# A change to a kernel

A Trainium2 kernel in Tile for eight cores. Each change is traced through the code before it is run; then its result is given, and at the end why.

## The inputs

From the reference program:

~~~python
D_MODEL = 1024
BATCH = 1
SEQ = 1024
DEPTH = 1
N_META = 16
EPS = 1e-6
D_FF = 2816
CHUNK = 64
A_DK = 128
A_DV = 128
A_HEADS = D_MODEL // A_DV
A_CONV = 4
A_WK = A_HEADS * A_DK
A_WV = A_HEADS * A_DV
B_N = 64
B_HEADS = D_MODEL // B_N
B_W = B_HEADS * B_N
W_LORA = 64
AA_LORA = 64
G_LORA = 160
B_GN_EPS = B_N * 1e-5
B_COLS = 3 * B_W + W_LORA + AA_LORA + G_LORA
IN_SIZES = (A_WK, A_WK, A_WV, A_WV, A_HEADS, A_HEADS, B_COLS, D_MODEL, D_MODEL)
IN_TOTAL = sum(IN_SIZES)
kernel_name = "meta_macaron_deltanet_rwkv7_hybrid"
~~~

The reference program's inputs, by name, type and shape, before any split over the cores:

~~~text
x: bfloat16 [1, 1024, 1024]
meta_tokens: bfloat16 [16, 1024]
ffn1_norm: bfloat16 [1, 1024]
ffn1_w_gu: bfloat16 [1, 1024, 5632]
ffn1_w_down: bfloat16 [1, 2816, 1024]
mix_norm: bfloat16 [1, 1024]
w_in: bfloat16 [1, 1024, 9520]
a_conv_w: bfloat16 [1, 4, 3072]
a_log_rate: bfloat16 [1, 8]
a_dt_bias: bfloat16 [1, 8]
a_out_norm: bfloat16 [1, 128]
b_shift_mu: bfloat16 [1, 3360]
b_w0: bfloat16 [1, 1024]
b_w_up: bfloat16 [1, 64, 1024]
b_a0: bfloat16 [1, 1024]
b_a_up: bfloat16 [1, 64, 1024]
b_g_up: bfloat16 [1, 160, 1024]
b_k_k: bfloat16 [1, 1024]
b_k_a: bfloat16 [1, 1024]
b_r_k: bfloat16 [1, 16, 64]
b_ln_gain: bfloat16 [1, 1024]
b_ln_bias: bfloat16 [1, 1024]
w_out: bfloat16 [1, 1024, 1024]
ffn2_norm: bfloat16 [1, 1024]
ffn2_w_gu: bfloat16 [1, 1024, 5632]
ffn2_w_down: bfloat16 [1, 2816, 1024]
final_norm: bfloat16 [1024]
~~~

## The kernel

This version passes the check below. Parts that the changes do not touch are left out, as marked.

~~~python
import math
from contextlib import ExitStack
import concourse.bass as bass
from concourse import mybir
from concourse.kernels.custom_comms import mesh
from concourse.libnrt import TRN2_NUM_CORES_PER_NODE as NODE
from concourse.libnrt import PhysicalAddress, get_dma_mask_from_physical, logical_to_physical_core_id
F = mybir.dt.float32
B = mybir.dt.bfloat16
A = mybir.AluOpType
AF = mybir.ActivationFunctionType
G8 = [list(range(8))]
ALL = ("core_a", "core_b", "hbm")
P = 128
S = 1152
NB = 9
# ... lines 17 to 40 left out
def gather_to_first(tc, cc, dsts, srcs):
# ... lines 42 to 45 left out
    for arm in tc.SwitchCoreId([mybir.EngineType.Pool], n=NODE if tabs[0] == tabs[1] else 4 * NODE):
# ... lines 47 to 49 left out
        for dst, src, sem in zip(dsts, srcs, cc.sems):
            cc.remote_dma(dst[:, rank, :], src, remote_sem=sem, pid=pa.pnc, routing_id=pa.rid, dma_engine_mask=mask)
        if rank == 0:
            inc = sum(bin(m).count("1") for _, to, m in tab.values() if to == phys)
            for dst, sem in zip(dsts, cc.sems):
                cc.wait_inc(sem, inc, acquire=[dst[:]])
# ... lines 56 to 58 left out
def pair_send(tc, cc, transfers, sems):
    tabs = [peers(0), peers(1)]
    for arm in tc.SwitchCoreId([mybir.EngineType.Pool], n=NODE if tabs[0] == tabs[1] else 4 * NODE):
        phys, mask = tabs[arm.node_id_4 & 1][arm.pa.phys]
        pa = PhysicalAddress.from_phys(phys)
        for (dst, src), sem in zip(transfers, sems):
            cc.remote_dma(dst, src, remote_sem=sem, pid=pa.pnc, routing_id=pa.rid, dma_engine_mask=mask)
# ... lines 66 to 68 left out
def kernel(tc, ins, outs):
    nc = tc.nc
    V, ACT, PE, PL, SP = nc.vector, nc.scalar, nc.tensor, nc.gpsimd, nc.sync
    with ExitStack() as top:
# ... lines 73 to 77 left out
        def ps(shape, dt=F, name=None):
            cnt[0] += 1
            return psp.tile(shape, dt, name=name or f"ps{cnt[0]}", tag="ps")
        def copy(i, out, in_):
            if i % 2 == 0:
                ACT.activation(out, in_, AF.Copy)
            else:
                V.tensor_copy(out, in_)
# ... lines 86 to 101 left out
        idb = cst.tile([P, P], B, name="idb")
        ones = cst.tile([P, P], B, name="ones")
        bones = cst.tile([P, P], B, name="bones")
# ... lines 105 to 111 left out
        msk = cst.tile([P, 2, P], B, name="msk")
# ... lines 113 to 126 left out
        NR = 30
# ... lines 128 to 130 left out
        def prow_load(key, n, src, w=P):
# ... lines 132 to 147 left out
        PL.dma_start(out=sc2[:, 0:1], in_=ins["a_log_rate"][0:1, 0:1].to_broadcast([P, 1]))
        PL.dma_start(out=sc2[:, 1:2], in_=ins["a_dt_bias"][0:1, 0:1].to_broadcast([P, 1]))
# ... lines 150 to 154 left out
        def col(key, j=0, n=P):
            if key in ("ffn1_norm", "mix_norm", "ffn2_norm"):
                return pcn[0:n, rows[key] + j : rows[key] + j + 1]
            return pc[0:n, rows[key] + j : rows[key] + j + 1]
# ... lines 159 to 163 left out
        def norm_T(pool, src, gkey, n, out):
            sq = pool.tile([P, 8, n], B, name=f"sq{gkey}")
# ... lines 166 to 176 left out
        def norm_split(pool, src, gkey, n, outs_):
            sq = pool.tile([P, 8, n], B, name=f"sq{gkey}")
# ... lines 179 to 228 left out
        with tc.sbuf_pool(name="f1", bufs=1) as f1:
# ... lines 230 to 293 left out
            with tc.collective(replica_groups=G8, shared_outs=[ev[0][:], ev[1][:], evl[:]], sems=3) as cc:
                sent = [(ev[i][:], u2[:, 4 * i : 4 * i + 4, :]) for i in range(2)] + [(evl[:], lo[:])]
                for (dst, src), sem in zip(sent, cc.sems):
                    cc.remote_dma_broadcast_einops(dst, src, remote_sem=sem, repeat="R p k t -> S p R k t")
                for (dst, _), sem in zip(sent, cc.sems):
                    cc.wait_inc(sem, 16, acquire=[dst])
# ... lines 300 to 320 left out
        merged = cst.tile([P, 1024], B, name="merged")
# ... lines 322 to 333 left out
        with tc.sbuf_pool(name="f2", bufs=1, reuse_waits="tile") as f2:
# ... lines 335 to 375 left out
            for t in fall:
                PL.memset(t[:], 0.0)
            with tc.collective(replica_groups=G8, shared_outs=[t[:] for t in fall], sems=2, alternate_barrier_sems=True) as cc:
                for h in range(2):
                    hs = slice(512 * h, 512 * h + 512)
# ... lines 381 to 386 left out
class Sched:
# ... lines 388 to 390 left out
    def __init__(self):
        self.clock = {"PE": 0.0, "V": 0.0, "ACT": 0.0, "PL": 0.0}
# ... lines 393 to 402 left out
    def rel(self, n=1):
        self.banks = sorted(self.banks + [self.dep] * n)
    def done(self, *names):
        for x in names:
            self.ev.setdefault(x, self.dep)
# ... lines 408 to 418 left out
    def run(self, gens):
        live = []
        for g in gens:
            task = K()
            task.gen, task.want, task.ready = g, 0, 0.0
            live.append(task)
        while live:
            ts = [(self.start(t), t) for t in live]
            ok = [x for x, _ in ts if x is not None]
            assert ok, [(t.gen.__name__, t.want) for t in live]
            m = min(ok) + self.SLACK
            at, task = next((x, t) for x, t in ts if x is not None and x <= m)
            if isinstance(task.want, int):
                del self.banks[: task.want]
                ready = task.ready
                if task.want:
                    ready = at
            else:
                ready = at
            self.ready = self.dep = ready
            self.eng = None
            try:
                task.want = next(task.gen)
                task.ready = self.dep + (self.HOP if self.eng else 0.0)
            except StopIteration:
                live.remove(task)
class Timed:
    def __init__(self, eng, name, sc):
        self._eng, self._name, self._sc = eng, name, sc
    def __getattr__(self, op):
        f = getattr(self._eng, op)
        name, sc = self._name, self._sc
        def call(*a, **kw):
            i = f(*a, **kw)
            n = math.prod(a[0].shape[1:])
# ... lines 454 to 457 left out
            elif name == "PL":
# ... lines 459 to 462 left out
                c = 60 + 0.3 * n
            else:
                psum = any("PSUM" in str(getattr(x, "space", "")) for x in a[1:3])
                c = 65 + n * (1.04 if op == "scalar_tensor_tensor" or psum else 0.52 if op != "tensor_scalar" else 0.28)
            sc.note(name, c)
            return i
        return call
def mix(tc, nc, ins, mx, ps, g):
    sc = Sched()
    V, ACT, PE, PL = (Timed(e, n, sc) for e, n in ((nc.vector, "V"), (nc.scalar, "ACT"), (nc.tensor, "PE"), (nc.gpsimd, "PL")))
    SP = nc.sync
    idb, ones, bones, msk, lvm, rst, sel, onf = (g[k] for k in ("idb", "ones", "bones", "msk", "lvm", "rst", "sel", "onf"))
# ... lines 475 to 481 stand in the diff
        if sc.clock["ACT"] <= sc.clock["V"] + 200:
            ACT.activation(out, in_, AF.Copy)
        else:
            V.tensor_copy(out, in_)
    def tb(name, shape=None):
        return mx.tile(shape or [P, S], B, name=name, tag="b", bufs=NBUF_B)
    def tf(name, shape=None, dt=F):
        return mx.tile(shape or [P, S], dt, name=name, tag="f", bufs=NBUF_F)
    def blk(t, b):
        return t[:, 128 * b : 128 * b + 128]
    def d3(t):
        return t[:].rearrange("p (b t) -> p b t", t=P)
    R64 = slice(64, S)
    X_ = slice(128, S)
    cc = [0]
    def evac(out, in_):
        cc[0] += 1
        copy(cc[0], out, in_)
    phases = {"p": [], "s": [], "r": [], "e": [], "q": []}
    before = {"s": "p", "r": "s", "e": "r", "q": "e"}
    def act(ph, *a, **kw):
        i = ACT.activation(*a, **kw)
        if ph in before:
            for o in phases[before[ph]]:
                nosync(i, o)
        later = list(phases)[list(phases).index(ph) + 1 :]
        assert not any(phases[x] for x in later), (ph, later)
        phases[ph].append(i)
        return i
    def zero64(t, n=P):
        PL.memset(t[0:n, 0:64], 0.0)
    def bcast(m, n, k=NB):
        return m.unsqueeze(1).to_broadcast([P, n, P])
    def chunked(t, cols=R64):
        return t[:, cols].rearrange("p (c t) -> p c t", t=64)
    def proj(m0, mn, put):
        for i in range(3):
            yield 1
            p = ps([P, 384], name=f"pj{m0}_{i}")
            for k in range(8):
                lt = win[:, k, m0 : m0 + mn]
                if i < 2:
                    mm = PE.matmul(p[0:mn, :], lt, ev[k // 4][:, 3 * i : 3 * i + 3, k % 4, 0:128], start=(k == 0), stop=(k == 7))
                else:
                    PE.matmul(p[0:mn, 0:256], lt, ev[k // 4][:, 6:8, k % 4, 0:128], start=(k == 0), stop=(k == 7), skip_group_check=True)
                    PE.matmul(p[0:mn, 256:272], lt, ev[k // 4][:, 0:8, k % 4, 128:130], start=False, stop=(k == 7), skip_group_check=True)
# ... lines 528 to 530 left out
            if i < 2:
                put(p[0:mn, :], slice(128 + 384 * i, 512 + 384 * i))
            else:
                put(p[0:mn, 0:256], slice(896, 1152))
                put(p[0:mn, 256:272], slice(112, 128))
            rel()
    def raw(name, m0):
        t = tb(name)
        PL.memset(t[:, 0:112], 0.0)
        def put(src, cols):
            evac(t[:, cols], src)
        yield from proj(m0, P, put)
        return t
    def diag(name, c, n=P):
        d = mx.tile([P, P], B, name=name, tag="dg", bufs=8)
        V.tensor_scalar(d[0:n, 0:n], idb[0:n, 0:n], c, None, A.mult)
        return d
    def rwkv_proj(nm, m, j):
        rw = yield from raw("raw_" + nm, 128 * m)
        d = tb("d_" + nm)
        (V if nm == "bk" else PL).tensor_tensor(d[:, R64], rw[:, 63 : S - 1], rw[:, R64], A.subtract)
        t = tb("s_" + nm)
        zero64(t)
        V.scalar_tensor_tensor(t[:, R64], d[:, R64], col(f"mu{j}"), rw[:, R64], A.mult, A.add)
        setattr(T, "s_" + nm, t)
        done("s_" + nm)
    def conv(nm, j, rw):
        t = tb("s_" + nm)
        zero64(t)
        dgs = [diag(f"cw{nm}_{i}", col(f"cw{j}", i)) for i in range(4)]
        if nm == "av":
# ... lines 562 to 564 left out
        for c0, cn in GR:
            yield 1
            p = ps([P, 384])
            for i in range(4):
                PE.matmul(p[:, 0:cn], dgs[i][:], rw[:, c0 - 3 + i : c0 - 3 + i + cn], start=(i == 0), stop=(i == 3))
            yield 0
            if nm == "av":
                act("e", t[:, c0 : c0 + cn], p[:, 0:cn], AF.Tanh)
                V.scalar_tensor_tensor(t[:, c0 : c0 + cn], t[:, c0 : c0 + cn], 1.0, p[:, 0:cn], A.add, A.mult)
            else:
                act("s", t[:, c0 : c0 + cn], p[:, 0:cn], AF.Silu)
            rel()
        setattr(T, "s_" + nm, t)
        done("s_" + nm)
    def conv_task(nm, j):
        yield ("raw_" + nm,)
        yield from conv(nm, j, getattr(T, "raw_" + nm))
# ... lines 582 to 584 left out
    def proj_stream():
        yield from proj_a("ak", 1)
        yield from rwkv_proj("bk", 5, 1)
        yield from proj_a("aq", 0)
        yield from rwkv_proj("r", 4, 0)
        yield from proj_a("av", 2)
        yield from rwkv_proj("bv", 6, 2)
        done("proj")
    def gate_stream():
        yield ("proj",)
        for nm, m in (("z", 3), ("ga", 7), ("gb", 8)):
            t = tb("raw_" + nm)
            def put(src, cols, t=t):
                if cols.start >= 128:
                    evac(t[:, cols], src)
            yield from proj(128 * m, P, put)
            setattr(T, "raw_" + nm, t)
        T.ret = g["open_right"]()
        done("gates_raw")
# ... lines 604 to 609 left out
    def shift(rw, key, j, dst, n=P):
# ... lines 611 to 613 left out
        for c0, cn in GR:
# ... lines 615 to 622 left out
    def lora():
# ... lines 624 to 626 left out
        beta = tb("beta")
        rl = tf("rl")
        for j in (1, 0):
            for c0, cn in GR:
                cs = slice(c0, c0 + cn)
# ... lines 632 to 641 left out
        T.beta, T.rl = beta, rl
# ... lines 643 to 649 left out
        for c0, cn in GR:
            cs = slice(c0, c0 + cn)
# ... lines 652 to 654 left out
            p2 = ps([P, 384])
# ... lines 656 to 660 left out
        T.tw, T.ta = tw, ta
        done("lora")
        T.raw_g0, T.raw_g1 = raw_g0, raw_g1
    def glora():
        yield ("R",)
        raw_g0, raw_g1 = T.raw_g0, T.raw_g1
        sg0 = tb("sg0")
        yield from shift(raw_g0, "mu3", 1, lambda p, cs: act("e", sg0[:, cs], p, AF.Tanh, scale=0.5))
        sg1 = tb("sg1")
        PL.memset(sg1[:], 0.0)
        yield from shift(raw_g1, "mu5", 0, lambda p, cs: act("e", sg1[0:32, cs], p[0:32, :], AF.Tanh, scale=0.5), 32)
        V.tensor_scalar(sg0[:, R64], sg0[:, R64], 0.5, 0.5, A.mult, A.add)
        V.tensor_scalar(sg1[0:32, R64], sg1[0:32, R64], 0.5, 0.5, A.mult, A.add)
        gate = tb("gate")
        for c0, cn in GR:
            cs = slice(c0, c0 + cn)
            yield 1
            p = ps([P, 384])
            PE.matmul(p[:, 0:cn], lup[:, 1, :], sg0[:, cs], start=True, stop=False)
            PE.matmul(p[:, 0:cn], lup[:, 2, :], sg1[:, cs], start=False, stop=True)
            yield 0
            evac(gate[:, cs], p[:, 0:cn])
            rel()
        T.gate = gate
        done("gate")
    def inv_norm(src, om, eps_col, scale, cols, name, ph="r"):
        sq = tb(name + "_sq")
        ACT.activation(sq[:, cols], src[:, cols], AF.Square)
        out = tb(name + "_r")
        grs = GR if cols.start == 64 else [(128, 512), (640, 512)]
        for c0, cn in grs:
            yield 1
            p = ps([P, 512])
            PE.matmul(p[:, 0:cn], om, sq[:, c0 : c0 + cn], start=True, stop=True)
            yield 0
            act(ph, out[:, c0 : c0 + cn], p[:, 0:cn], AF.Abs_reciprocal_sqrt, bias=eps_col, scale=scale)
            rel()
        return out
    def tail_exp(cum, name, scale):
        d = tf(name + "_d")
        V.tensor_tensor(chunked(d), chunked(cum)[:, :, 63:64].to_broadcast([P, 17, 64]), chunked(cum), A.subtract)
        e = tb(name + "_e")
        act("e", e[:, R64], d[:, R64], AF.Exp, scale=scale)
        return e
    def prod(name, a, b, eng=None):
        t = tb(name)
        zero64(t)
        (eng or V).tensor_tensor(t[:, R64], a[:, R64], b[:, R64], A.mult)
        return t
    G3 = ((0, 3), (3, 3), (6, 3))
    G5 = ((0, 5), (5, 4))
    def transp(src, name):
        t = tb(name, [P, NB, P])
        for b0, bn in G5:
            yield 1
            p = ps([P, 8, P], B)
            for i in range(bn):
                PE.transpose(p[:, i, :], src(b0 + i), idb[:])
            yield 0
            copy(0, t[:, b0 : b0 + bn, :], p[:, 0:bn, :])
            rel()
        return t
    S_ALL = ("lora", "s_ak", "s_aq")
    nr = []
    def norm_done(x):
        nr.append(x)
        done(x)
        if len(nr) == 3:
            done("R")
    def kk_norm():
        yield S_ALL + ("s_bk",)
        kk = tb("kk")
        zero64(kk)
        V.tensor_scalar(kk[:, R64], T.s_bk[:, R64], col("b_k_k"), None, A.mult)
        kr = yield from inv_norm(kk, bones[:], eps6, 1.0, R64, "kk")
        V.tensor_tensor(kk[:, R64], kk[:, R64], kr[:, R64], A.mult)
        T.kk = kk
        norm_done("kk")
    def dk_norm():
        yield S_ALL
        kr = yield from inv_norm(T.s_ak, ones[:], eps6, 1.0, R64, "dk")
        T.kh = prod("kh", T.s_ak, kr)
        T.kb = prod("kb", T.kh, T.beta)
        norm_done("dk")
    def dq_norm():
        yield S_ALL
        qr = yield from inv_norm(T.s_aq, ones[:], eq6, 128.0, R64, "dq")
        T.qh = prod("qh", T.s_aq, qr)
        norm_done("dq")
    def rwkv_ops():
        yield ("lora",)
        tw = T.tw
        V.tensor_scalar(tw[:, R64], tw[:, R64], 1.0, None, A.add)
        H = tf("H")
        V.tensor_tensor_scan(H[:, R64], rst[:, R64], tw[:, R64], 0.0, A.mult, A.add)
        yield ("R",)
        rG = tb("rG")
        rN = tb("rN")
        act("e", rN[:, R64], H[:, R64], AF.Exp, scale=-C0)
        act("e", rG[:, R64], H[:, R64], AF.Exp, scale=C0)
        rk_, kk = T.s_bk, T.kk
        rT = tail_exp(H, "rT", C0)
        rL = mx.tile([P, 18], F, name="rL")
        act("e", rL[:, 1:18], chunked(H)[:, :, 63], AF.Exp, scale=C0)
        T.rL = rL
        ta = T.ta
        k2 = tb("k2")
        V.tensor_scalar(k2[:, R64], ta[:, R64], hw0[:, 2:3], hw0[:, 3:4], A.mult, A.add)
        V.tensor_tensor(k2[:, R64], k2[:, R64], rk_[:, R64], A.mult)
        yield 0
        bn_ = tb("bn_")
        V.tensor_scalar(bn_[:, R64], ta[:, R64], -0.5, -0.5, A.mult, A.add)
        V.tensor_tensor(bn_[:, R64], bn_[:, R64], kk[:, R64], A.mult)
        yield 0
        AR = tf("AR", [P, NB, 2, P], B)
        PL.memset(AR[:, 0, :, 0:64], 0.0)
        rGp = tb("rGp")
        V.tensor_copy(rGp[:, 65:S], rG[:, 64 : S - 1])
        V.memset(chunked(rGp)[:, :, 0:1], 1.0)
        V.tensor_tensor(AR[:, 0, 0, 64:128], kk[:, 64:128], rGp[:, 64:128], A.mult)
        V.tensor_tensor(AR[:, 1:9, 0, :], d3(kk)[:, 1:9, :], d3(rGp)[:, 1:9, :], A.mult)
        Bt = prod("Bt", bn_, rN)
        yield ("s_r",)
        rr = T.s_r
        V.tensor_tensor(AR[:, 0, 1, 64:128], rr[:, 64:128], rG[:, 64:128], A.mult)
        V.tensor_tensor(AR[:, 1:9, 1, :], d3(rr)[:, 1:9, :], d3(rG)[:, 1:9, :], A.mult)
        T.AR, T.Bt = AR, Bt
        done("AR")
        Kt = prod("Kt", k2, rN)
# ... lines 790 to 845 stand in the diff
        Cc = tf("Cc")
        V.tensor_tensor_scan(Cc[:, R64], rst[:, R64], rl[:, R64], 0.0, A.mult, A.add)
        V.memset(Cc[:, 0:64], 0.0)
        yield 0
        yield 1
        pc_ = ps([P, 16])
        for b in range(NB):
            lo = 64 if b == 0 else 0
            PE.matmul(pc_[lo:128, b : b + 1], Cc[0:1, 128 * b + lo : 128 * b + 128], onf[0:1, 0:1], start=True, stop=True)
        yield 0
        ccol = mx.tile([P, 16], F, name="ccol")
        V.memset(ccol[:, 0:1], 0.0)
        V.tensor_copy(ccol[64:128, 0:1], pc_[64:128, 0:1])
        V.tensor_copy(ccol[:, 1:9], pc_[:, 1:9])
        rel()
        Df = tf("Df")
        for b in range(NB):
            (PL if b % 3 else V).tensor_scalar(blk(Df, b), blk(Cc, b), ccol[:, b : b + 1], 0.0, A.subtract, A.max)
        yield ("R",)
        kh, kb, qh = T.kh, T.kb, T.qh
        Di = tb("Di")
        act("e", Di[:], Df[:], AF.Exp, scale=nrate[:])
        Ds = tb("Ds")
        V.scalar_tensor_tensor(d3(Ds), d3(Di), -1.0, bcast(msk[:, 0, :], NB), A.mult, A.mult)
        V.tensor_tensor(d3(Di), d3(Di), bcast(msk[:, 1, :], NB), A.mult)
        eG = tb("eG")
        act("e", eG[:, R64], Cc[:, R64], AF.Exp, scale=nrate[:])
        eT = tail_exp(Cc, "dT", nrate[:])
# ... lines 874 to 917 stand in the diff
        Y = mx.tile([P, 3, P], B, name=f"Y{h}_{b0}", tag="i", bufs=NBUF_I)
        Cs = [mx.tile([P, 3, P], B, name=f"C{h}_{b0}_{i}", tag="i", bufs=NBUF_I) for i in range(2)]
        def level_mask(li):
            C = Cs[li % 2]
            (V if li == 1 else PL).tensor_tensor(C[:, 0:bn, :], NT, bcast(lvm[:, li, :], bn), A.mult)
            return C
        C = level_mask(1)
        for li in range(1, 6):
            yield 1
            p = ps([P, 4, P], B)
            for i in range(bn):
                PE.transpose(p[:, i, :], XT[:, i, :], idb[:])
            yield 0
            copy(li, X[:, 0:bn, :], p[:, 0:bn, :])
            rel()
# ... lines 933 to 935 left out
            for i in range(bn):
                PE.matmul(p[:, i, :], C[:, i, :], X[:, i, :], start=True, stop=True)
            yield 0
            copy(0, Y[:, 0:bn, :], p[:, 0:bn, :])
            rel()
            yield 1
            p = ps([P, 4, P])
            fold = sc.clock["ACT"] + 500 < sc.clock["V"]
            for i in range(bn):
                PE.matmul(p[:, i, :], Y[:, i, :], XT[:, i, :], start=True, stop=not fold)
                if fold:
                    PE.matmul(p[:, i, :], idb[:], XT[:, i, :], start=False, stop=True)
            yield 0
            if fold:
                ACT.activation(XT, p[:, 0:bn, :], AF.Copy)
            else:
# ... lines 952 to 961 stand in the diff
        act("e", zt[:, X_], T.raw_z[:, X_], AF.Tanh, scale=0.5)
        act("e", T.raw_ga[:, X_], T.raw_ga[:, X_], AF.Tanh, scale=0.5)
        act("e", T.raw_gb[:, X_], T.raw_gb[:, X_], AF.Tanh, scale=0.5)
        yield 0
        PL.tensor_scalar(zt[:, X_], zt[:, X_], 0.5, 0.5, A.mult, A.add)
        PL.tensor_tensor(T.raw_z[:, X_], T.raw_z[:, X_], zt[:, X_], A.mult)
        PL.tensor_scalar(T.raw_ga[:, X_], T.raw_ga[:, X_], 0.5, 0.5, A.mult, A.add)
        PL.tensor_tensor(T.raw_z[:, X_], T.raw_z[:, X_], T.raw_ga[:, X_], A.mult)
# ... lines 970 to 1013 stand in the diff
        PT, Q = getattr(T, tag + "PT"), getattr(T, tag + "Q")
        setattr(T, tag + "X", Xs)
        V.tensor_copy(Xs[:, 2, :], Q[:, 1, :])
        done(f"{tag}X2")
        for c in range(2, 17):
            yield (f"{tag}PQ{c}",)
            yield 1
            p = ps([P, P])
            PE.matmul(p[:], PT[:, c, :], Xs[:, c, :], start=True, stop=True)
            yield 0
# ... lines 1024 to 1044 stand in the diff
            for i in range(2):
                c = 2 * b + i
# ... lines 1047 to 1150 stand in the diff
    w = ins["w_in"]
    offs = [0, 1024, 2048, 3072, 4112, 5136, 6160, 7472, 8496]
    order = [5, 4, 6, 1, 0, 2, 3, 7, 8]
    def wload(dst, n, off):
        nc.sync.dma_start(out=win[:, :, dst : dst + n], in_=w[0, :, off].rearrange("(k p) n -> p k n", p=P))
    wload(1152, 288, slice(7184, 7472))
    wload(1440, 16, slice(4096, 4112))
    for m in order:
        wload(128 * m, 128, bass.ds(pid * 128 + offs[m], 128))
    lup = rp.tile([P, 3, P], B, name="lup")
    nc.vector.memset(lup[:], 0.0)
    nc.sync.dma_start(out=lup[0:64, 0, :], in_=ins["b_w_up"][0, :, :])
    nc.sync.dma_start(out=lup[64:128, 0, :], in_=ins["b_a_up"][0, :, :])
# ... lines 1164 to 1166 left out
~~~

## The check

Each version is built for the chip and then run in the instruction-level simulator with its race detector on. The run must end, and the outputs must be finite and agree with the reference within bounds. A version can fail by a data race, a semaphore race, a deadlock, NaN or inf, wrong values, a read of memory that it has not written, or a refusal by the build. The simulator fills memory that was never written with NaN and refuses most reads of bytes that still belong to an earlier tile. Tile gives a tile its slot at its first write; tiles of one tag take their slots in the order in which the code first writes them, while other ready work may be reordered; a deadlock over slots is found when the kernel is built.

## Change 1, to the kernel above

~~~diff
--- before.py
+++ after.py
@@ -475,7 +475,7 @@
     col, hw0, epsc, nrate, dtb = (g[k] for k in ("col", "hw0", "epsc", "nrate", "dtb"))
     merged, win, lup, ev, evl, nosync = (g[k] for k in ("merged", "win", "lup", "ev", "evl", "nosync"))
     eps6, eq6, epsg = epsc[:, 0:1], epsc[:, 1:2], epsc[:, 2:3]
-    NBUF_B, NBUF_F, NBUF_I = 26, 12, 36
+    NBUF_B, NBUF_F, NBUF_I = 26, 13, 36
     rel, done = sc.rel, sc.done
     T = K()
     def copy(i, out, in_):
@@ -790,56 +790,94 @@
         T.Kt = Kt
         done("Kt")
         yield 0
-        Bh = prod("Bh", bn_, rT, PL)
-        Kh = prod("Kh", k2, rT, PL)
-        T.Bht = yield from transp(lambda b: blk(Bh, b), "Bht")
-        T.Kht = yield from transp(lambda b: blk(Kh, b), "Kht")
-        rkb = tb("rkb")
-        V.tensor_scalar(rkb[:, X_], rr[:, X_], col("b_r_k"), None, A.mult)
-        V.tensor_tensor(rkb[:, X_], rkb[:, X_], k2[:, X_], A.mult)
-        T.rkb = rkb
-        yield ("s_bv",)
-        T.Vt = yield from transp(lambda b: blk(T.s_bv, b), "Vt")
-        RH = tf("RH", [P, NB, 2, P], B)
-        for b0, bn in G5:
-            yield 1
-            p = ps([P, 8, P], B)
-            for i in range(bn):
-                PE.transpose(p[:, i, :], AR[:, b0 + i, 0, :], idb[:])
-            yield 0
-            copy(0, RH[:, b0 : b0 + bn, :, 64:128], p[:, 0:bn, :].rearrange("p b (h c) -> p b h c", h=2))
-            rel()
-        T.RH = RH
-        yield ("MK",)
-        for b0, bn in G3:
-            yield 1
-            p = ps([P, 4, 2, 64])
-            for i in range(bn):
-                for h in range(2):
-                    PE.matmul(p[:, i, h, :], T.MK[h][:, b0 + i, 0, :], T.Vt[:, b0 + i, 64 * h : 64 * h + 64], start=True, stop=True)
-            yield 0
-            copy(0, RH[:, b0 : b0 + bn, :, 0:64], p[:, 0:bn, :, :])
-            rel()
-        done("RH")
-    T.NR, T.MK = {}, {}
-    def rwkv_mats(h, kind):
+        T.Bh = prod("Bh", bn_, rT, PL)
+        T.Kh = prod("Kh", k2, rT, PL)
+        T.k2 = k2
+        done("BK")
+    def shared(name, make):
+        if name not in T.__dict__:
+            setattr(T, name, make())
+        return getattr(T, name)
+    def big(name):
+        return shared(name, lambda: tf(name, [P, NB, 2, P], B))
+    def small(name):
+        return shared(name, lambda: tb(name, [P, NB, P]))
+    def halves(t):
+        return t[:].rearrange("p (b f) n -> p b f n", f=2)
+    def rwkv_mats(h, kind, b0):
         yield ("AR", "Kt")
         hp = slice(64 * h, 64 * h + 64)
-        dst = tf(f"{kind}{h}", [P, NB, 2, P], B)
+        dst = big(f"{kind}{h}")
         lt = T.Bt if kind == "NR" else T.Kt
-        for b0 in range(0, NB, 2):
-            bn = min(2, NB - b0)
+        for b1, bn in ((b0, 2), (b0 + 2, 1)):
             yield 1
             p = ps([P, 2, 2, P])
             for i in range(bn):
-                PE.matmul(p[:, i, :, :], blk(lt[hp, :], b0 + i), T.AR[hp, b0 + i, :, :], start=True, stop=True)
-            yield 0
-            V.tensor_tensor(dst[:, b0 : b0 + bn, :, :], p[:, 0:bn, :, :], msk[:].unsqueeze(1).to_broadcast([P, bn, 2, P]), A.mult)
-            rel()
-        (T.NR if kind == "NR" else T.MK)[h] = dst
-        done(f"{kind}{h}")
-        if kind == "MK" and len(T.MK) == 2:
-            done("MK")
+                PE.matmul(p[:, i, :, :], blk(lt[hp, :], b1 + i), T.AR[hp, b1 + i, :, :], start=True, stop=True)
+            yield 0
+            V.tensor_tensor(dst[:, b1 : b1 + bn, :, :], p[:, 0:bn, :, :], msk[:].unsqueeze(1).to_broadcast([P, bn, 2, P]), A.mult)
+            rel()
+        done(f"{kind}{h}_{b0}")
+    def three(srcs_dsts, b0):
+        yield 1
+        p = ps([P, 8, P], B)
+        for j, (src, _) in enumerate(srcs_dsts):
+            for i in range(3):
+                PE.transpose(p[:, 3 * j + i, :], src(b0 + i), idb[:])
+        yield 0
+        for j, (_, put) in enumerate(srcs_dsts):
+            put(p[:, 3 * j : 3 * j + 3, :])
+        rel()
+    def into(dst, b0):
+        return lambda src: copy(0, dst[:, b0 : b0 + 3, :], src)
+    def rwkv_tr(b0):
+        yield ("BK",)
+        yield from three([(lambda b: blk(T.Bh, b), into(small("Bht"), b0)), (lambda b: blk(T.Kh, b), into(small("Kht"), b0))], b0)
+        yield ("s_bv",)
+        RH = big("RH")
+        def put(src):
+            copy(0, RH[:, b0 : b0 + 3, :, 64:128], src.rearrange("p b (h c) -> p b h c", h=2))
+        yield from three([(lambda b: blk(T.s_bv, b), into(small("Vt"), b0)), (lambda b: T.AR[:, b, 0, :], put)], b0)
+        done(f"tr_{b0}")
+    def rwkv_rh(b0):
+        yield (f"MK0_{b0}", f"MK1_{b0}", f"tr_{b0}")
+        yield 1
+        p = ps([P, 4, 2, 64])
+        for i in range(3):
+            for h in range(2):
+                PE.matmul(p[:, i, h, :], getattr(T, f"MK{h}")[:, b0 + i, 0, :], T.Vt[:, b0 + i, 64 * h : 64 * h + 64], start=True, stop=True)
+        yield 0
+        copy(0, T.RH[:, b0 : b0 + 3, :, 0:64], p[:, 0:3, :, :])
+        rel()
+        done(f"RH_{b0}")
+    def diag_tiles():
+        yield ("BK", "dB")
+        T.rPT = tf("rPT", [P, 18, P], B)
+        T.dPT = tf("dPT", [P, 18, P], B)
+        T.rQ = tf("rQ", [P, 18, P], B)
+        PL.memset(T.rQ[:], 0.0)
+        for c in range(2, 17):
+            PL.tensor_scalar(T.rPT[:, c, :], idb[:], T.rL[:, c : c + 1], None, A.mult)
+            PL.tensor_scalar(T.dPT[:, c, :], idb[:], T.eL[:, c : c + 1], None, A.mult)
+            if c % 5 == 1:
+                yield 0
+        done("diag")
+    def bonus():
+        yield ("BK", "s_bv", "s_r")
+        rkb = tb("rkb")
+        V.tensor_scalar(rkb[:, X_], T.s_r[:, X_], col("b_r_k"), None, A.mult)
+        V.tensor_tensor(rkb[:, X_], rkb[:, X_], T.k2[:, X_], A.mult)
+        bon = tb("bon")
+        for c0 in (128, 640):
+            cs = slice(c0, c0 + 512)
+            yield 1
+            p = ps([P, 512])
+            PE.matmul(p[:], bones[:], rkb[:, cs], start=True, stop=True)
+            yield 0
+            V.tensor_tensor(bon[:, cs], p[:], T.s_bv[:, cs], A.mult)
+            rel()
+        T.bon = bon
+        done("bon")
     def delta_ops():
         yield ("lora",)
         rl = T.rl
@@ -874,44 +912,44 @@
         eL = mx.tile([P, 18], F, name="eL")
         act("e", eL[:, 1:18], chunked(Cc)[:, :, 63], AF.Exp, scale=nrate[:])
         T.eL = eL
-        NT = tb("dNT", [P, NB, P])
-        for b0, bn in G3:
-            yield 1
-            p = ps([P, 4, P])
-            for i in range(bn):
-                PE.matmul(p[:, i, :], blk(kh, b0 + i), blk(kb, b0 + i), start=True, stop=True)
-            yield 0
-            V.tensor_tensor(NT[:, b0 : b0 + bn, :], p[:, 0:bn, :], d3(Ds)[:, b0 : b0 + bn, :], A.mult)
-            rel()
-        T.NTd = NT
-        done("NTd")
-        aT = tb("daT", [P, NB, P])
-        for b0, bn in G3:
-            yield 1
-            p = ps([P, 4, P])
-            for i in range(bn):
-                PE.matmul(p[:, i, :], blk(kh, b0 + i), blk(qh, b0 + i), start=True, stop=True)
-            yield 0
-            V.tensor_tensor(aT[:, b0 : b0 + bn, :], p[:, 0:bn, :], d3(Di)[:, b0 : b0 + bn, :], A.mult)
-            rel()
-        T.aT = aT
+        T.Ds, T.Di = Ds, Di
+        done("dD")
+        yield 0
+        T.kbg = prod("kbg", kb, eG)
+        T.ktl = prod("ktl", kh, eT)
+        T.qg = prod("qg", qh, eG, PL)
+        done("dB")
         yield ("s_av",)
-        vb = prod("vb", T.s_av, T.beta)
-        kbg = prod("kbg", kb, eG)
-        ktl = prod("ktl", kh, eT)
-        T.qg = prod("qg", qh, eG, PL)
-        T.vbt = yield from transp(lambda b: blk(vb, b), "vbt")
-        T.kbt = yield from transp(lambda b: blk(kbg, b), "kbt")
-        T.ktt = yield from transp(lambda b: blk(ktl, b), "ktt")
-        done("dops")
-    T.TT = {}
-    def inv_task(h, b0, bn, nt):
-        yield ((f"NR{h}",) if h < 2 else ("NTd",))
+        T.vb = prod("vb", T.s_av, T.beta)
+        done("dV")
+    def delta_mats(name, lhs, rhs, dec, b0):
+        yield ("dD",)
+        dst = small(name)
+        lt, rt = getattr(T, lhs), getattr(T, rhs)
+        yield 1
+        p = ps([P, 4, P])
+        for i in range(3):
+            PE.matmul(p[:, i, :], blk(lt, b0 + i), blk(rt, b0 + i), start=True, stop=True)
+        yield 0
+        V.tensor_tensor(dst[:, b0 : b0 + 3, :], p[:, 0:3, :], d3(getattr(T, dec))[:, b0 : b0 + 3, :], A.mult)
+        rel()
+        done(f"{name}_{b0}")
+    def delta_tr(b0):
+        yield ("dB",)
+        yield from three([(lambda b: blk(T.kbg, b), into(small("kbt"), b0)), (lambda b: blk(T.ktl, b), into(small("ktt"), b0))], b0)
+        yield ("dV",)
+        yield from three([(lambda b: blk(T.vb, b), into(small("vbt"), b0))], b0)
+        done(f"dtr_{b0}")
+    def inv_task(h, b0):
+        bn = 3
         bs = slice(b0, b0 + bn)
-        NT = nt()[:, bs, :]
-        if h not in T.TT:
-            T.TT[h] = tb(f"TT{h}", [P, NB, P])
-        XT = T.TT[h][:, bs, :]
+        if h < 2:
+            yield (f"NR{h}_{b0}",)
+            NT = getattr(T, f"NR{h}")[:, bs, 0, :]
+        else:
+            yield (f"NTd_{b0}",)
+            NT = T.NTd[:, bs, :]
+        XT = small(f"TT{h}")[:, bs, :]
         V.tensor_tensor(XT, NT, bcast(lvm[:, 0, :], bn), A.mult)
         V.tensor_tensor(XT, XT, bcast(idb[:], bn), A.add)
         X = mx.tile([P, 3, P], B, name=f"X{h}_{b0}", tag="i", bufs=NBUF_I)
@@ -952,10 +990,7 @@
                 V.tensor_tensor(XT, p[:, 0:bn, :], XT, A.add)
             rel()
             C = C2
-        T.n[h] = T.n.get(h, 0) + 1
-        if T.n[h] == 3:
-            done(f"TT{h}")
-    T.n = {}
+        done(f"TT{h}_{b0}")
     def gates():
         yield ("gates_raw", "R", "gate")
         zt = tb("zt")
@@ -970,44 +1005,43 @@
         PL.tensor_scalar(T.raw_gb[:, X_], T.raw_gb[:, X_], 0.5, 0.5, A.mult, A.add)
         PL.tensor_tensor(T.raw_gb[:, X_], T.raw_gb[:, X_], T.gate[:, X_], A.mult)
         done("gates")
-    def rwkv_post():
-        UW = tf("UW", [P, NB, 2, P], B)
-        yield ("TT0", "TT1", "RH")
-        for b0 in range(0, NB, 2):
-            bn = min(2, NB - b0)
+    def rwkv_post(b0):
+        yield (f"TT0_{b0}", f"TT1_{b0}", f"RH_{b0}", "diag")
+        UW = big("UW")
+        for b1, bn in ((b0, 2), (b0 + 2, 1)):
             yield 1
             p = ps([P, 2, 2, P])
             for i in range(bn):
                 for h in range(2):
-                    PE.matmul(p[:, i, h, :], T.TT[h][:, b0 + i, :], T.RH[:, b0 + i, h, :], start=True, stop=True)
-            yield 0
-            copy(0, UW[:, b0 : b0 + bn, :, :], p[:, 0:bn, :, :])
-            rel()
-        T.UW = UW
-        done("UW")
-        T.rPT = tf("rPT", [P, 18, P], B)
-        T.rQ = tf("rQ", [P, 18, P], B)
-        PL.memset(T.rPT[:], 0.0)
-        PL.memset(T.rQ[:], 0.0)
-        for c in range(1, 17):
-            b, hf = c // 2, c % 2
-            tp = slice(64 * hf, 64 * hf + 64)
-            yield 1
-            pP = ps([P, 2, 64])
+                    PE.matmul(p[:, i, h, :], getattr(T, f"TT{h}")[:, b1 + i, :], T.RH[:, b1 + i, h, :], start=True, stop=True)
+            yield 0
+            copy(0, UW[:, b1 : b1 + bn, :, :], p[:, 0:bn, :, :])
+            rel()
+        done(f"UW_{b0}")
+        yield 2
+        pp = [ps([P, 3, 2, 64]) for _ in range(2)]
+        for i in range(3):
+            for hf in range(2):
+                b, c = b0 + i, 2 * (b0 + i) + hf
+                tp = slice(64 * hf, 64 * hf + 64)
+                for h in range(2):
+                    hp = slice(64 * h, 64 * h + 64)
+                    if c > 1:
+                        PE.matmul(pp[hf][hp, i, 0, :], UW[tp, b, h, 64:128], T.Bht[tp, b, hp], start=True, stop=True)
+                    if c > 0:
+                        PE.matmul(pp[hf][hp, i, 1, :], T.Bht[tp, b, hp], UW[tp, b, h, 0:64], start=True, stop=False, skip_group_check=True)
+                        PE.matmul(pp[hf][hp, i, 1, :], T.Kht[tp, b, hp], T.Vt[tp, b, hp], start=False, stop=True, skip_group_check=True)
+        yield 0
+        for hf in range(2):
+            ip = 1 if b0 == 0 else 0
+            iq = 1 if b0 == 0 and hf == 0 else 0
             for h in range(2):
                 hp = slice(64 * h, 64 * h + 64)
-                if c > 1:
-                    PE.matmul(pP[hp, 0, :], UW[tp, b, h, 64:128], T.Bht[tp, b, hp], start=True, stop=True)
-                PE.matmul(pP[hp, 1, :], T.Bht[tp, b, hp], UW[tp, b, h, 0:64], start=True, stop=False, skip_group_check=True)
-                PE.matmul(pP[hp, 1, :], T.Kht[tp, b, hp], T.Vt[tp, b, hp], start=False, stop=True, skip_group_check=True)
-            yield 0
-            for h in range(2):
-                hp = slice(64 * h, 64 * h + 64)
-                if c > 1:
-                    V.scalar_tensor_tensor(T.rPT[hp, c, hp], idb[hp, hp], T.rL[hp, c : c + 1], pP[hp, 0, :], A.mult, A.add)
-                ACT.activation(T.rQ[hp, c, hp], pP[hp, 1, :], AF.Copy)
-            rel()
-            done(f"rPQ{c}")
+                d = halves(T.rPT)[hp, b0 + ip : b0 + 3, hf, hp]
+                V.tensor_tensor(d, pp[hf][hp, ip:3, 0, :], d, A.add)
+                copy(0, halves(T.rQ)[hp, b0 + iq : b0 + 3, hf, hp], pp[hf][hp, iq:3, 1, :])
+        rel(2)
+        done(*[f"rPQ{c}" for c in range(max(1, 2 * b0), 2 * b0 + 6)])
     def chain(tag):
         yield (tag + "PQ1",)
         Xs = tf(tag + "Xs", [P, 18, P], B)
@@ -1024,21 +1058,20 @@
             V.tensor_tensor(Xs[:, c + 1, :], p[:], Q[:, c, :], A.add)
             rel()
             done(f"{tag}X{c + 1}")
-    def rwkv_out():
-        yield ("UW",)
-        RW = tb("RW")
-        for q in range(2):
-            yield 1
-            p = ps([P, 4, P])
-            for i in range(4):
-                b = 1 + 4 * q + i
-                for h in range(2):
-                    PE.matmul(p[64 * h : 64 * h + 64, i, :], T.UW[:, b, h, 64:128], T.NR[h][:, b, 1, :], start=True, stop=True)
-            yield 0
-            V.tensor_tensor(d3(RW)[:, 1 + 4 * q : 5 + 4 * q, :], p[:], T.AR[:, 1 + 4 * q : 5 + 4 * q, 1, :], A.add)
-            rel()
-        y = tb("y")
-        for b in range(1, 9):
+    def rwkv_out(b0):
+        yield (f"UW_{b0}",)
+        RW, y = shared("RW", lambda: tb("RW")), shared("y", lambda: tb("y"))
+        b1 = max(b0, 1)
+        bn = b0 + 3 - b1
+        yield 1
+        p = ps([P, 4, P])
+        for i in range(bn):
+            for h in range(2):
+                PE.matmul(p[64 * h : 64 * h + 64, i, :], T.UW[:, b1 + i, h, 64:128], getattr(T, f"NR{h}")[:, b1 + i, 1, :], start=True, stop=True)
+        yield 0
+        V.tensor_tensor(d3(RW)[:, b1 : b1 + bn, :], p[:, 0:bn, :], T.AR[:, b1 : b1 + bn, 1, :], A.add)
+        rel()
+        for b in range(b1, b1 + bn):
             yield (f"rX{2 * b + 1}",)
             yield 1
             p = ps([P, P])
@@ -1047,104 +1080,120 @@
                 PE.matmul(p[:, 64 * i : 64 * i + 64], T.rX[:, c, :], RW[:, 64 * c : 64 * c + 64], start=(i == 0), stop=False, skip_group_check=True)
             for h in range(2):
                 hp = slice(64 * h, 64 * h + 64)
-                PE.matmul(p[hp, :], T.UW[:, b, h, 0:64], T.NR[h][:, b, 1, :], start=False, stop=False, skip_group_check=True)
-                PE.matmul(p[hp, :], T.Vt[:, b, hp], T.MK[h][:, b, 1, :], start=False, stop=True, skip_group_check=True)
+                PE.matmul(p[hp, :], T.UW[:, b, h, 0:64], getattr(T, f"NR{h}")[:, b, 1, :], start=False, stop=False, skip_group_check=True)
+                PE.matmul(p[hp, :], T.Vt[:, b, hp], getattr(T, f"MK{h}")[:, b, 1, :], start=False, stop=True, skip_group_check=True)
             yield 0
             copy(0, blk(y, b), p[:])
             rel()
-        yc = tb("yc")
-        bon = tb("bon")
-        for c0, cn in ((128, 512), (640, 512)):
-            cs = slice(c0, c0 + cn)
+        done(f"y_{b0}")
+    E_ALL = ("dD", "dB", "dV", "BK", "gates", "bon")
+    def rwkv_half(hf):
+        yield (("y_0", "y_3") if hf == 0 else ("y_3", "y_6")) + E_ALL
+        cs = slice(128 + 512 * hf, 640 + 512 * hf)
+        y, yc, sq, yr = T.y, shared("yc", lambda: tb("yc")), shared("ysq", lambda: tb("ysq")), shared("yr", lambda: tb("yr"))
+        yield 1
+        p = ps([P, 512])
+        PE.matmul(p[:], bones[:], y[:, cs], start=True, stop=True)
+        yield 0
+        V.scalar_tensor_tensor(yc[:, cs], p[:], -1.0 / 64, y[:, cs], A.mult, A.add)
+        rel()
+        ACT.activation(sq[:, cs], yc[:, cs], AF.Square)
+        yield 1
+        p = ps([P, 512])
+        PE.matmul(p[:], bones[:], sq[:, cs], start=True, stop=True)
+        yield 0
+        act("q", yr[:, cs], p[:], AF.Abs_reciprocal_sqrt, bias=epsg, scale=1.0 / 64)
+        rel()
+        V.tensor_tensor(yc[:, cs], yc[:, cs], yr[:, cs], A.mult)
+        V.tensor_scalar(yc[:, cs], yc[:, cs], col("b_ln_gain"), col("b_ln_bias"), A.mult, A.add)
+        V.tensor_tensor(yc[:, cs], yc[:, cs], T.bon[:, cs], A.add)
+        V.tensor_tensor(yc[:, cs], yc[:, cs], T.raw_gb[:, cs], A.mult)
+        done(f"yo{hf}")
+    def delta_post(b0):
+        yield (f"TT2_{b0}", f"dtr_{b0}", "diag")
+        U, W = small("dU"), small("dW")
+        for rhs, dst in ((T.vbt, U), (T.kbt, W)):
+            yield 1
+            p = ps([P, 4, P])
+            for i in range(3):
+                PE.matmul(p[:, i, :], T.TT2[:, b0 + i, :], rhs[:, b0 + i, :], start=True, stop=True)
+            yield 0
+            copy(0, dst[:, b0 : b0 + 3, :], p[:, 0:3, :])
+            rel()
+        done(f"dUW_{b0}")
+        dQ = shared("dQ", lambda: tf("dQ", [P, 18, P], B))
+        for kind in range(2):
             yield 2
-            p = ps([P, 512])
-            PE.matmul(p[:], bones[:], y[:, cs], start=True, stop=True)
-            p2 = ps([P, 512])
-            PE.matmul(p2[:], bones[:], T.rkb[:, cs], start=True, stop=True)
-            yield 0
-            V.scalar_tensor_tensor(yc[:, cs], p[:], -1.0 / 64, y[:, cs], A.mult, A.add)
-            V.tensor_tensor(bon[:, cs], p2[:], T.s_bv[:, cs], A.mult)
+            pp = [ps([P, 4, P]) for _ in range(2)]
+            for i in range(3):
+                for hf in range(2):
+                    b, c = b0 + i, 2 * (b0 + i) + hf
+                    tp = slice(64 * hf, 64 * hf + 64)
+                    if kind == 0 and c > 1:
+                        PE.matmul(pp[hf][:, i, :], W[tp, b, :], T.ktt[tp, b, :], start=True, stop=True)
+                    if kind == 1 and c > 0:
+                        PE.matmul(pp[hf][:, i, :], T.ktt[tp, b, :], U[tp, b, :], start=True, stop=True)
+            yield 0
+            for hf in range(2):
+                i0 = 1 if b0 == 0 and (kind == 0 or hf == 0) else 0
+                if kind == 0:
+                    d = halves(T.dPT)[:, b0 + i0 : b0 + 3, hf, :]
+                    V.tensor_tensor(d, d, pp[hf][:, i0:3, :], A.subtract)
+                else:
+                    copy(0, halves(dQ)[:, b0 + i0 : b0 + 3, hf, :], pp[hf][:, i0:3, :])
             rel(2)
-        yield ("dops", "gates", "AR", "s_av")
-        yr = yield from inv_norm(yc, bones[:], epsg, 1.0 / 64, X_, "y", "q")
-        V.tensor_tensor(yc[:, X_], yc[:, X_], yr[:, X_], A.mult)
-        V.tensor_scalar(yc[:, X_], yc[:, X_], col("b_ln_gain"), col("b_ln_bias"), A.mult, A.add)
-        V.tensor_tensor(yc[:, X_], yc[:, X_], bon[:, X_], A.add)
-        yield ("gates",)
-        V.tensor_tensor(yc[:, X_], yc[:, X_], T.raw_gb[:, X_], A.mult)
-        T.yo = yc
-        done("yo")
-    def delta_post():
-        yield ("TT2", "dops")
-        U = tb("dU", [P, NB, P])
-        W = tb("dW", [P, NB, P])
-        TT = T.TT[2]
-        for b0, bn in G3:
-            for rhs, dst in ((T.vbt, U), (T.kbt, W)):
-                yield 1
-                p = ps([P, 4, P])
-                for i in range(bn):
-                    PE.matmul(p[:, i, :], TT[:, b0 + i, :], rhs[:, b0 + i, :], start=True, stop=True)
-                yield 0
-                evac(dst[:, b0 : b0 + bn, :], p[:, 0:bn, :])
-                rel()
-        T.U, T.W = U, W
-        done("dUW")
-        T.dPT = tf("dPT", [P, 18, P], B)
-        T.dQ = tf("dQ", [P, 18, P], B)
-        for c in range(1, 17):
-            b, hf = c // 2, c % 2
-            tp = slice(64 * hf, 64 * hf + 64)
-            yield 1
-            pP = ps([P, 2, P])
-            if c > 1:
-                PE.matmul(pP[:, 0, :], W[tp, b, :], T.ktt[tp, b, :], start=True, stop=True)
-            PE.matmul(pP[:, 1, :], T.ktt[tp, b, :], U[tp, b, :], start=True, stop=True)
-            yield 0
-            if c > 1:
-                V.scalar_tensor_tensor(T.dPT[:, c, :], idb[:], T.eL[:, c : c + 1], pP[:, 0, :], A.mult, A.subtract)
-            ACT.activation(T.dQ[:, c, :], pP[:, 1, :], AF.Copy)
-            rel()
-            done(f"dPQ{c}")
-    def delta_out():
-        yield ("dUW",)
-        QW = tb("QW")
-        for q in range(2):
-            yield 1
-            p = ps([P, 4, P])
-            for i in range(4):
-                b = 1 + 4 * q + i
-                PE.matmul(p[:, i, :], T.W[:, b, :], T.aT[:, b, :], start=True, stop=True)
-            yield 0
-            V.tensor_tensor(d3(QW)[:, 1 + 4 * q : 5 + 4 * q, :], d3(T.qg)[:, 1 + 4 * q : 5 + 4 * q, :], p[:], A.subtract)
-            rel()
-        o = tb("o")
-        for b in range(1, 9):
+        done(*[f"dPQ{c}" for c in range(max(1, 2 * b0), 2 * b0 + 6)])
+    def delta_out(b0):
+        yield (f"dUW_{b0}", f"aT_{b0}")
+        QW, o = shared("QW", lambda: tb("QW")), shared("o", lambda: tb("o"))
+        b1 = max(b0, 1)
+        bn = b0 + 3 - b1
+        yield 1
+        p = ps([P, 4, P])
+        for i in range(bn):
+            PE.matmul(p[:, i, :], T.dW[:, b1 + i, :], T.aT[:, b1 + i, :], start=True, stop=True)
+        yield 0
+        V.tensor_tensor(d3(QW)[:, b1 : b1 + bn, :], d3(T.qg)[:, b1 : b1 + bn, :], p[:, 0:bn, :], A.subtract)
+        rel()
+        for b in range(b1, b1 + bn):
             yield (f"dX{2 * b + 1}",)
             yield 1
             p = ps([P, P])
             for i in range(2):
                 c = 2 * b + i
                 PE.matmul(p[:, 64 * i : 64 * i + 64], T.dX[:, c, :], QW[:, 64 * c : 64 * c + 64], start=(i == 0), stop=False, skip_group_check=True)
-            PE.matmul(p[:], T.U[:, b, :], T.aT[:, b, :], start=False, stop=True, skip_group_check=True)
+            PE.matmul(p[:], T.dU[:, b, :], T.aT[:, b, :], start=False, stop=True, skip_group_check=True)
             yield 0
             copy(0, blk(o, b), p[:])
             rel()
-        yield ("dops", "gates", "AR", "s_av")
-        orr = yield from inv_norm(o, ones[:], eps6, 1.0 / 128, X_, "o", "q")
-        V.tensor_tensor(o[:, X_], o[:, X_], orr[:, X_], A.mult)
-        yield ("gates",)
-        V.scalar_tensor_tensor(o[:, X_], o[:, X_], col("a_out_norm"), T.raw_z[:, X_], A.mult, A.mult)
-        yield ("yo",)
-        V.tensor_tensor(merged[:], o[:, X_], T.yo[:, X_], A.add)
-    nts = [lambda: T.NR[0][:, :, 0, :], lambda: T.NR[1][:, :, 0, :], lambda: T.NTd[:]]
-    sc.run(
-        [lora(), conv_task("ak", 1), kk_norm(), dk_norm(), conv_task("aq", 0), dq_norm()]
-        + [chain("r"), chain("d"), rwkv_ops(), delta_ops(), conv_task("av", 2), rwkv_mats(0, "NR"), rwkv_mats(1, "NR")]
-        + [proj_stream()]
-        + [inv_task(h, b0, bn, nts[h]) for b0, bn in G3 for h in (0, 1, 2)]
-        + [rwkv_mats(0, "MK"), rwkv_mats(1, "MK"), rwkv_post(), delta_post(), rwkv_out(), delta_out(), glora(), gates(), gate_stream()]
-    )
+        done(f"o_{b0}")
+    def delta_half(hf):
+        yield (("o_0", "o_3") if hf == 0 else ("o_3", "o_6")) + E_ALL
+        cs = slice(128 + 512 * hf, 640 + 512 * hf)
+        o, sq, orr = T.o, shared("osq", lambda: tb("osq")), shared("orr", lambda: tb("orr"))
+        ACT.activation(sq[:, cs], o[:, cs], AF.Square)
+        yield 1
+        p = ps([P, 512])
+        PE.matmul(p[:], ones[:], sq[:, cs], start=True, stop=True)
+        yield 0
+        act("q", orr[:, cs], p[:], AF.Abs_reciprocal_sqrt, bias=eps6, scale=1.0 / 128)
+        rel()
+        V.tensor_tensor(o[:, cs], o[:, cs], orr[:, cs], A.mult)
+        V.scalar_tensor_tensor(o[:, cs], o[:, cs], col("a_out_norm"), T.raw_z[:, cs], A.mult, A.mult)
+        yield (f"yo{hf}",)
+        V.tensor_tensor(merged[:, 512 * hf : 512 * hf + 512], o[:, cs], T.yc[:, cs], A.add)
+    tasks = [lora(), conv_task("ak", 1), kk_norm(), dk_norm(), conv_task("aq", 0), dq_norm()]
+    tasks += [chain("r"), chain("d"), rwkv_ops(), delta_ops(), conv_task("av", 2), proj_stream()]
+    for b0 in (0, 3, 6):
+        tasks += [delta_mats("NTd", "kh", "kb", "Ds", b0), rwkv_mats(0, "NR", b0), rwkv_mats(1, "NR", b0)]
+        tasks += [inv_task(0, b0), inv_task(1, b0), inv_task(2, b0), rwkv_mats(0, "MK", b0), rwkv_mats(1, "MK", b0)]
+        tasks += [rwkv_tr(b0), rwkv_rh(b0), rwkv_post(b0), delta_tr(b0), delta_post(b0), delta_mats("aT", "kh", "qh", "Di", b0)]
+        tasks += [rwkv_out(b0), delta_out(b0)]
+        if b0 == 0:
+            tasks += [diag_tiles()]
+        else:
+            tasks += [rwkv_half(b0 // 3 - 1), delta_half(b0 // 3 - 1)]
+    sc.run(tasks + [glora(), bonus(), gates(), gate_stream()])
     return T.ret
 def load_win(nc, ins, rp, pid):
     win = rp.tile([P, 8, 1456], B, name="win")
~~~

### Trace

1. Hunks in order.
   - `NBUF_F` goes from 12 to 13: one more slot of tag "f", 4608 bytes per partition.
   - `rwkv_ops` now ends at `done("BK")`. Transposes, the RH work and rkb leave it; Bh, Kh and k2 are kept on T.
   - `shared`, `big`, `small` and `halves` are new; `rwkv_mats` takes a group b0 of three blocks.
   - `three`, `rwkv_tr`, `rwkv_rh`, `diag_tiles` and `bonus` are new. They touch Bht, Kht, Vt, RH, rPT, dPT, rQ and bon, with PSUM tiles of tag "ps".
   - `delta_ops` is cut; `delta_mats`, `delta_tr` and the `inv_task` inputs go per group.
   - `rwkv_post(b0)` adds PSUM onto rPT through `halves`. `delta_post(b0)` does the same on dPT, by subtraction.
   - `rwkv_out`, `delta_out` and the two `_half` tasks are split by group and by column half.
   - The task list is rebuilt.

2. PSUM shapes. In `three`, `p = ps([P, 8, P], B)` is 8·128·2 = 2048 bytes, one bank, and at most 3·1+2 = 5 is the highest index used. `ps([P, 3, 2, 64])` in fp32 is 1536 bytes. `ps([P, 4, P])` is 2048 bytes. Each fits in a bank, and the Trainium skill's PSUM page gives 2 KiB per bank. `yield 2` followed by two `ps` calls matches `rel(2)`. This closes.

3. Engines. The new GpSimd work is `PL.tensor_scalar(T.rPT[:, c, :], idb[:], T.rL[:, c : c + 1], None, A.mult)` and the memset of rQ, all in SBUF. No PSUM operand is handed to `PL`. Each new V instruction takes one PSUM tensor, for example `V.tensor_tensor(d, pp[hf][hp, ip:3, 0, :], d, A.add)`. That is legal.

4. Accumulation groups in `rwkv_post`. Within one bank, column block `[i, 1]` of quadrants hp gets `start=True, stop=False`, then `start=False, stop=True`, issued back to back. The next `start=True` in that bank clears bits but not data, and the earlier pair is complete by then. Does the other h disturb it? h=0 writes partitions 0-63 and h=1 writes 64-127, so the quadrants differ. This closes.

5. Ready events. `diag_tiles` waits for "BK" and "dB". rL is set before "BK" in `rwkv_ops`, and eL before "dB" in `delta_ops`. `rwkv_post` waits for "TT0_", "TT1_", "RH_" and "diag". "RH_" follows "MK0_", "MK1_" and "tr_", and "tr_" comes after Bht, Kht and Vt are written for the group. `delta_post` waits for "dtr_", which covers kbt, ktt and vbt. The names exist under the spelling that is read: `small` and `big` set T attributes, and `T.dU`, `T.dW`, `T.TT2` and `T.NTd` come from them. This closes.

6. Slots of tag "f". Long-lived tiles are AR, RH, NR0, NR1, MK0, MK1, UW, rPT, rQ, rXs, dPT, dQ and dXs, thirteen in all. Short-lived ones are rl, H, rT_d, Cc, Df and dT_d, each dead once its reader has run. Thirteen slots cover thirteen long tiles. Tag "b" holds more tiles for longer, since Bh, Kh, kh, kb, Ds and Di stay until group 6 has read them. Whether 26 slots are enough depends on the order that `Sched.start` gives, and that code is left out. This stays an open possibility.

7. Now rPT by index. The write is `for c in range(2, 17):`, so c runs 2, 3, ..., 16. Each trip fills the whole `[P, P]` plane, because idb is multiplied by a per-partition scalar, so off-diagonal zeros are included. Planes 0, 1 and 17 of the eighteen get no write. The old `PL.memset(T.rPT[:], 0.0)` is removed; the new memset is for rQ alone.

8. Who touches rPT next? `d = halves(T.rPT)[hp, b0 + ip : b0 + 3, hf, hp]`, where `halves` maps plane c = 2b + f.
   - First trip, b0 = 0: ip = 1, blocks 1 and 2. hf = 0 gives c = 2 and 4; hf = 1 gives c = 3 and 5. All are written.
   - Middle trip, b0 = 3: ip = 0, blocks 3 to 5, c = 6, 8, 10 and 7, 9, 11. All are written.
   - Last trip, b0 = 6: ip = 0, blocks 6 to 8. hf = 0 gives c = 12, 14, 16. hf = 1 gives c = 13, 15, 17.

   Plane 17 is in the read.

9. Is plane 17 perhaps only written there? The instruction is `V.tensor_tensor(d, pp[hf][hp, ip:3, 0, :], d, A.add)`; d is both output and second input. So it reads plane 17 before writing it. The PSUM side is sound: c = 17 passes `if c > 1`, so `pp[1][hp, 2, 0, :]` is written. The fault is the SBUF operand alone.

10. Could another line fill plane 17 of rPT first? `chain` only reads `PT[:, c, :]` for c in 2 to 16. `diag_tiles` makes the tile itself with `T.rPT = tf("rPT", [P, 18, P], B)`, and the only earlier accesses to it are the fifteen `PL.tensor_scalar` lines and the adds of groups 0 and 3. None reaches plane 17. The old code stopped at `range(1, 17)`, so it never formed chunk 17 and needed no write there.

11. The bytes of plane 17 are the last 256 of the 4608 in that slot. The slot is either fresh or passed on from an earlier "f" tile such as H or Cc, whose bytes are still there. Either way the read is of bytes this tile never wrote.

12. dPT has the same shape. `d = halves(T.dPT)[:, b0 + i0 : b0 + 3, hf, :]` with b0 = 6, hf = 1 reads plane 17, and `V.tensor_tensor(d, d, pp[hf][:, i0:3, :], A.subtract)` takes it as input. `diag_tiles` wrote dPT for 2 to 16 only. So two instructions read unwritten bytes.

13. Does a NaN from plane 17 reach the outputs? `chain` multiplies up to c = 16 and produces X17, and plane 17 of PT is not used. dQ and rQ at c = 17 are only copied into. The outputs would stay finite, so the symptom is the refused read and not a NaN in an output.

14. Remaining places. `bonus` reads `s_r`, k2 and s_bv after "BK", "s_bv" and "s_r". The half tasks cover columns 128 to 640 and 640 to 1152. Half 0 needs blocks 1 to 4, which "y_0" and "y_3" give; half 1 needs blocks 5 to 8, which "y_3" and "y_6" give. These close.

15. Weighing. The read of plane 17 happens on every schedule, in group 6 of `rwkv_post` and `delta_post`. A slot shortage in tag "b" is only possible and would show at build. The forecast is a read of memory never written, met in the simulator at the last group.

Verdict before the run: it reads memory that it has not written, or goes out of bounds (chance of passing: 4 in 100).

### Result

The version read memory that it had not written, or went out of bounds.

~~~text
concourse.bass_interp.WorkerFailure: Worker process crashed during simulation: 1 (exit code 1), 2 (exit code 1), 3 (exit code 1), 4 (exit code 1), 5 (exit code 1), 6 (exit code 1), 7 (exit code 1), 8 (exit code 1)
Worker 1 raised RuntimeError: Attempt to read data for sbuf tensor rPT_1754 (id: 169) accessed memory that's potentially conflicting with
- tw_1183 (line 489, id: 83)
~~~

## Trying a fix

Steps 8 to 10 found this: the read by rPT_1754 of plane 17 meets bytes left by tw_1183, an earlier tile whose line 489 is the tag "f" allocation. Step 12's dPT has the same gap. The repair can write both planes; their shared loop does that, since rL and eL hold column 17.

~~~diff
--- before.py
+++ after.py
@@ -857,5 +857,5 @@
         T.rQ = tf("rQ", [P, 18, P], B)
         PL.memset(T.rQ[:], 0.0)
-        for c in range(2, 17):
+        for c in range(2, 18):
             PL.tensor_scalar(T.rPT[:, c, :], idb[:], T.rL[:, c : c + 1], None, A.mult)
             PL.tensor_scalar(T.dPT[:, c, :], idb[:], T.eL[:, c : c + 1], None, A.mult)
~~~

Planes 2 to 17 of both tiles are now written before "diag", and the three groups read exactly those. Column 17 of rL and eL comes from the seventeenth chunk, so the operand is written. No tile or slot is added. Two more Pool instructions shift the clock of `Sched`, which could reorder tasks and expose a slot deadlock; a later fault may also have been hidden. Both seem less likely than a pass. Chance of passing: 85 in 100.

The patched version passed the check.

The run confirms that the write to plane 17 closes the refused read (the patched version was not run on a chip). It cures the fault, and the run found no slot deadlock or race behind it. The dPT write was not tested alone. The cost is two more GpSimd instructions; no overlap or part of the change is given up. The adds in group 6 could instead leave plane 17 out, since `chain` never reads it.

## Why change 1 failed

The deciding rule comes from the check as stated: most reads of bytes that still belong to an earlier tile are refused. By the code, the add takes `d` as an input as well as its output, so it reads it.

The old kernel was safe because it zeroed `rPT`, overwrote planes with `scalar_tensor_tensor` without reading them, and stopped at c = 16.

By the code only the checker objects: the result in plane 17 goes nowhere, and the write stays in `rPT`'s own slot (not run on a chip).

The trace in hindsight. The forecast was right. Step 8's last trip, c = 13, 15, 17, decided it.

Step 3, "Each new V instruction takes one PSUM tensor": the two `rkb` instructions, for example, take none. Its list of new GpSimd work also leaves out the `PL.tensor_scalar` into `T.dPT`, and the memset of rQ is not new, since the old `rwkv_post` had it.

Step 6's short-lived list omits `tw`, which the message places in tag "f".

Step 10, "the only earlier accesses": `chain("r")` may also read planes of groups 0 and 3 before group 6.

Step 12, "So two instructions": three read plane 17, two on `rPT` (h = 0 and 1) and one on `dPT`.

The result settles step 6's doubt: the simulator was reached, so no slot deadlock stopped the build. Step 11's alternative is settled too: the slot was passed on, from `tw`. The patched version has step 12's second fault repaired as well.

To carry over. When per-chunk overwrites become in-place adds over block ranges, compare the planes that the ranges read, at both ends, with the planes that the initialising loop writes, and look for a removed memset that covered the difference.
